# A change to a kernel

A Trainium2 kernel in raw Bass for eight cores. Each change is traced through the code before it is run; then its result is given, and at the end why.

## The inputs

From the reference program:

~~~python
D_MODEL = 1024
BATCH = 32
SEQ = 256
DEPTH = 2
DEC_BATCH = 8
DEC_SEQ = 4096
PAST_LEN = 256
GRID_W = 64
N_EVEN = (DEPTH + 1) // 2
N_ODD = DEPTH // 2
EPS = 1e-6
MLA_HEADS = 4
Q_LORA = 256
KV_LORA = 128
QK_NOPE = 128
QK_ROPE = 64
V_DIM = 128
MLA_WIDTH = MLA_HEADS * V_DIM
ROPE_THETA = 10000.0
Q_BLOCK = 128
POOL_WINDOWS = (2, 4, 8, 16)
POOL_GROUP = 128
POOL_WIDTH = len(POOL_WINDOWS) * POOL_GROUP
MIX_WIDTH_AB = MLA_WIDTH + POOL_WIDTH
SPLITS_AB = (Q_LORA, Q_LORA + KV_LORA, Q_LORA + KV_LORA + QK_ROPE,
             Q_LORA + KV_LORA + QK_ROPE + MLA_WIDTH,
             Q_LORA + KV_LORA + QK_ROPE + MLA_WIDTH + POOL_WIDTH)
IN_AB = Q_LORA + KV_LORA + QK_ROPE + MLA_WIDTH + 2 * POOL_WIDTH
CHUNK = 128
SGU_GROUPS = 4
C_WIDTH = D_MODEL
SGU_GROUP_DIM = C_WIDTH // SGU_GROUPS
IN_C = 3 * C_WIDTH
def setup_inputs(seed: int = 0) -> dict:
    key = jax.random.key(seed)
    ks = jax.random.split(key, 32)
    f32 = jnp.float32
    def nrm(k, shape, s=1.0):
        return jax.random.normal(k, shape, f32) * s
    def gain(k, shape):
        return 1.0 + 0.02 * jax.random.normal(k, shape, f32)
    D = D_MODEL
    return {
        "x_prompt": nrm(ks[0], (BATCH, SEQ, D)),
        "x_sample": nrm(ks[1], (DEC_BATCH, DEC_SEQ, D)),
        "cache_ckv": nrm(ks[2], (DEC_BATCH, N_EVEN, PAST_LEN, KV_LORA)),
        "cache_kpe": nrm(ks[3], (DEC_BATCH, N_EVEN, PAST_LEN, QK_ROPE)),
        "c": nrm(ks[4], (DEC_BATCH, D)),
        "c_ctx": nrm(ks[5], (D,)),
        "w_ada": nrm(ks[6], (DEPTH, D, 3 * D), 0.5 * D ** -0.5),
        "b_ada": nrm(ks[7], (DEPTH, 3 * D), 0.01),
        "norm_pre": gain(ks[8], (DEPTH, D)),
        "norm_post": gain(ks[9], (DEPTH, D)),
        "w_in_ap": nrm(ks[10], (N_EVEN, D, IN_AB), D ** -0.5),
        "q_norm": gain(ks[11], (N_EVEN, Q_LORA)),
        "w_uq": nrm(ks[12], (N_EVEN, Q_LORA, MLA_HEADS * (QK_NOPE + QK_ROPE)), Q_LORA ** -0.5),
        "kv_norm": gain(ks[13], (N_EVEN, KV_LORA)),
        "w_ukv": nrm(ks[14], (N_EVEN, KV_LORA, MLA_HEADS * (QK_NOPE + V_DIM)), KV_LORA ** -0.5),
        "w_pool": nrm(ks[15], (N_EVEN, len(POOL_WINDOWS), POOL_GROUP, POOL_GROUP), POOL_GROUP ** -0.5),
        "pool_scale": gain(ks[16], (N_EVEN, POOL_WIDTH)),
        "w_out_ap": nrm(ks[17], (N_EVEN, MIX_WIDTH_AB, D), MIX_WIDTH_AB ** -0.5),
        "w_in_c": nrm(ks[18], (N_ODD, D, IN_C), D ** -0.5),
        "sgu_ln_g": gain(ks[19], (N_ODD, C_WIDTH)),
        "sgu_ln_b": nrm(ks[20], (N_ODD, C_WIDTH), 0.01),
        "w_s": nrm(ks[21], (N_ODD, SGU_GROUPS, CHUNK, CHUNK), CHUNK ** -0.5),
        "b_s": gain(ks[22], (N_ODD, SGU_GROUPS, CHUNK)),
        "w_out_c": nrm(ks[23], (N_ODD, C_WIDTH, D), C_WIDTH ** -0.5),
    }
~~~

## The kernel

This version passes the check below. Parts that the changes do not touch are left out, as marked.

~~~python
import math
from contextlib import ExitStack
import numpy as np
import concourse.bass as bass
import concourse.mybir as mybir
from concourse.bass_utils import run_bass_kernel_spmd
F32 = mybir.dt.float32
BF16 = mybir.dt.bfloat16
AF = mybir.ActivationFunctionType
ALU = mybir.AluOpType
D = 1024
NCORES = 8
S_T = 4096
P_SEQ = 4
P_T = 256
PAST = 256
EPS = 1e-6
SM_SCALE = 192.0 ** -0.5
POOL_W = (2, 4, 8, 16)
QL0, KV0, KPE0, GA0, PI0, GB0 = 0, 256, 384, 448, 960, 1472
N_SB = S_T // 512
N_BLOCKS = N_SB + P_SEQ * P_T // 512
N_CACHED = (S_T + PAST) // 128
N_KEYS = N_CACHED + P_SEQ * P_T // 128
ARENA, ARENA_END = 16512, 229344
S_SLOTS = (2, 3)
def block(b):
    sample = b < N_SB
    return dict(b=b, sample=sample, j=0 if sample else 1, key0=4 * b if sample else N_CACHED + 4 * (b - N_SB))
def make_plan():
    n = dict(s0=0, s1=0, s2=0, s3=0, o=0, m=0, rs=0, sq=0, xn=0, kd=0, t=0, u=0, g=0, q=0, p=0, qt=0, st=0, ada=0, adad=0,
             unit=0, tail=0, a=0, a2=0, a3=0, v=0, vn=0, ug=0, sv=0, d=0, d2=0, h=0)
    plan = []
    rot = [0]
    def stage(k, adds=None, slot=False, **kw):
        if slot:
            sl = rot[0] % 4
            rot[0] += 1
            kw.update(sl=sl, sn=n["s%d" % sl])
            adds = dict(adds or {}, **{"s%d" % sl: 1})
        plan.append(dict(n, k=k, **kw))
        for name, by in (adds or {}).items():
            n[name] += by
        return plan[-1]
    def spots(k, last):
        return [(s["sl"], s["sn"] + 1) for s in plan if s["k"] == k][-last:]
    def norm1(b):
        stage("norm1", {"rs": 1, "sq": 4, "xn": 4}, **block(b))
    def trans1(b):
        for p in range(2):
            stage("trans1", {"t": 1}, slot=True, p=p, **block(b))
    def gates1(B):
        for p in range(2):
            stage("gate", {"g": 1}, slot=True, p=p, p_sl=(), **B)
    def pooled(b, u_sl, sb_sl):
        for p in range(2):
            stage("pool", {"p": 1}, slot=True, p=p, u_sl=u_sl[2 * b:2 * b + (3 if b + 1 < N_SB else 2)], g_sl=sb_sl[2 * b:2 * b + 2], **block(b))
    stage("setup")
    rot[0] = 2
    stage("ada0", slot=True)
    norm1(0)
    trans1(0)
    stage("ada0fin", slot=True)
    for sl, v in spots("trans1", 2):
        stage("evac1", sl=sl, sn=v - 1, p=int((sl, v) == spots("trans1", 1)[0]), **block(0))
    u_sl, sb_sl = [], []
    for b in range(N_BLOCKS):
        B = block(b)
        stage("prefetch1", **B)
        t_sl = spots("trans1", 2)
        for p in range(2):
            stage("k", {"rs": 1, "sq": 4, "kd": 1}, slot=True, p=p, t_sl=t_sl, **B)
        if b == 0:
            gates1(B)
            stage("foldq", slot=True)
            for p in range(4):
                stage("foldu", slot=True, p=p)
        for p in range(2):
            stage("u", {"u": 1}, slot=True, p=p, fold_sl=spots("foldu", 4), **B)
        u_sl = spots("u", 2 * N_BLOCKS)
        if b + 1 < N_BLOCKS:
            norm1(b + 1)
        if b:
            gates1(B)
        stage("qt", {"qt": 1}, slot=True, **B)
        if b == 0:
            stage("cache", slot=True)
        if b:
            pooled(b - 1, u_sl, sb_sl)
        p_sl = spots("pool", 2)
        for p in range(2, 4):
            stage("gate", {"g": 1}, slot=True, p=p, p_sl=spots("pool", 2), **B)
            sb_sl.append(spots("gate", 1)[0])
        if b + 1 < N_BLOCKS:
            trans1(b + 1)
        else:
            pooled(b, u_sl, sb_sl)
        for p in range(3):
            stage("q", {"q": 1}, slot=True, p=p, qt_sl=spots("qt", 1), fold_sl=spots("foldq", 1), **B)
        stage("store1", {"st": 1}, sa_sl=spots("gate", 4)[:2], q_sl=spots("q", 3), p_sl=p_sl, **B)
    stage("end1", p_sl=spots("pool", 2), q_sl=spots("q", 3))
    s_slots = (rot[0] % 4, (rot[0] + 1) % 4)
    assert s_slots == S_SLOTS, s_slots
# ... lines 104 to 111 left out
    def scores(f):
        if f < len(flat):
            i, u, jk = flat[f]
            sl = s_slots[f % 2]
            stage("s", {"s%d" % sl: 1}, f=f, i=i, jk=jk, sl=sl, sn=n["s%d" % sl], first=jk == 0 and u["hp"] == 0 and u["seq"] == 0,
                  hp=u["hp"] if u["sample"] else jk, **{k: u[k] for k in ("b", "sample", "seq", "key0")})
    def tail(f):
        for k, i, u, h, fin in later.pop(f, []):
            stage(k, {"m": 1}, i=i, h=h, **u)
            if fin:
                stage("store2", {"tail": 1}, **u)
                if u["b"] + 2 < N_SB:
                    stage("load2", **block(u["b"] + 2))
# ... lines 125 to 131 left out
        last = jk == u["steps"] - 1
# ... lines 133 to 152 left out
    def out1(b, t, o_end=0, m_end=0):
        stage("a", {"rs": 1, "sq": 1, "a": 1}, slot=True, t=t, o_end=o_end, m_end=m_end, **block(b))
        return plan[-1]
    def out2(s):
        stage("a2", {"rs": 1, "sq": 1, "a2": 1}, psl=s["sl"], psn=s["sn"], prs=s["rs"], t=s["t"], **block(s["b"]))
        return plan[-1]
    def out3(s):
        stage("a3", {"a3": 1}, prs=s["rs"], t=s["t"], **block(s["b"]))
    def fin1(b, t):
        stage("d", {"rs": 1, "sq": 1, "d": 1}, slot=True, t=t, **block(b))
        return plan[-1]
    def fin2(s):
        stage("d2", {"d2": 1}, psl=s["sl"], psn=s["sn"], prs=s["rs"], t=s["t"], **block(s["b"]))
    def trans3(b):
        for p in range(2):
            stage("trans3", {"h": 1}, slot=True, p=p, **block(b))
    def trans3t(t):
        stage("trans3t", slot=True, t=t, **block(0))
        return [(plan[-1]["sl"], plan[-1]["sn"] + 1)]
    def vals(b, t, t_sl=None):
        stage("v", {"rs": 1, "v": 1}, slot=True, t=t, t_sl=t_sl or spots("trans3", 2), **block(b))
        return plan[-1]
    def vnorm(s):
        stage("vn", {"vn": 1}, prs=s["rs"], t=s["t"], pv=s["v"], **block(s["b"]))
    def ug(b, c):
        stage("ug", {"ug": 1}, slot=True, c=c, **block(b))
    def sv(b, c):
        stage("sv", {"sv": 1}, slot=True, c=c, **block(b))
# ... lines 181 to 267 left out
def build_program():
    nc = bass.Bass("TRN2", target_bir_lowering=False)
    def din(name, shape):
        return nc.dram_tensor(name, list(shape), F32, kind="ExternalInput").ap()
    def dout(name, shape):
        return nc.dram_tensor(name, list(shape), F32, kind="ExternalOutput").ap()
    xs = din("xs", [S_T, D])
    xp = din("xp", [P_SEQ * P_T, D])
    cckv = din("cckv", [PAST, 128])
    ckpe = din("ckpe", [PAST, 64])
    condT = din("condT", [128, 8, 2])
    w_ada0s = din("w_ada0s", [D, D])
# ... lines 280 to 313 left out
    q_d = nc.dram_tensor("q_d", [N_BLOCKS, 128, 6, 512], BF16, kind="Internal").ap()
    sa_d = nc.dram_tensor("sa_d", [N_BLOCKS, 128, 4, 512], F32, kind="Internal").ap()
    mix_d = nc.dram_tensor("mix_d", [N_BLOCKS, 128, 8, 512], BF16, kind="Internal").ap()
    gp_d = nc.dram_tensor("gp_d", [2, 2, D], F32, kind="Internal").ap()
    sc_d = nc.dram_tensor("sc_d", [2, D], F32, kind="Internal").ap()
    with ExitStack() as es:
        where = [ARENA]
        def at(name, shape, dt):
            size = int(np.prod(shape[1:])) * (4 if dt == F32 else 2)
            t = nc.alloc_sbuf_tensor_at("sb_" + name, list(shape), dt, offset=where[0])
            where[0] += -(-size // 32) * 32
            return t
        ident = at("ident", [128, 128], BF16)
# ... lines 327 to 340 left out
        Gc = [at("Gc%d" % l, [128, 8, 2], F32) for l in range(2)]
        Sc = [mod0[:, 0], mod1[:, 1]]
# ... lines 343 to 347 left out
        ms = at("ms", [128, 8, 4], F32)
        epsd = at("epsd", [128, 8, 4], F32)
        rstd = at("rstd", [128, 8, 4], F32)
# ... lines 351 to 355 left out
        ckv_aug = at("ckv_aug", [128, N_KEYS, 130], BF16)
        kpeT = at("kpeT", [128, N_KEYS * 128], BF16)
        phase1 = where[0]
        x1 = at("x1", [128, 8, D], F32)
        xn = at("xn", [128, 4, D], BF16)
        hT = at("hT", [128, 8, 512], BF16)
        W_k = at("W_k", [128, 8, 448], BF16)
        W_g = at("W_g", [128, 8, 1024], BF16)
        W_u = at("W_u", [128, 8, 512], BF16)
        W_q = at("W_q", [128, 2, 6, 128], BF16)
        junk1 = at("junk1", [128, 2, D], BF16)
# ... lines 367 to 375 left out
        stage0 = where[0]
# ... lines 377 to 379 left out
        where[0] = stage0
        ada_f0 = at("ada_f0", [128, 8, D], F32)
        where[0] = stage0 + 36864
        temps = where[0]
        where[0] = phase1 + 40960
        ada_r = at("ada_r", [128, D], F32)
        where[0] = temps
# ... lines 387 to 389 left out
        ropeT = at("ropeT", [128, 2, 512], F32)
        ropeK = at("ropeK", [128, 4, 128], F32)
        qt = at("qt", [128, 2, 2, 512], F32)
        end1 = where[0]
        where[0] = rope0
        qpp = at("qpp", [128, 2, 2, 512], BF16)
        where[0] = temps
        W_piT = at("W_piT", [128, 4, D], BF16)
        W_pool = at("W_pool", [128, 4, 128], BF16)
        W_uqT = at("W_uqT", [128, 4, 256], BF16)
        W_ukT = at("W_ukT", [128, 4, 128], BF16)
        W_pef = at("W_pef", [128, 2, 2, 128], F32)
        where[0] = end1 - 8192
        sc0 = at("sc0", [128, 2, D], F32)
        where[0] = phase1 + 16384
        ada_f1 = at("ada_f1", [128, 4, D], F32)
        where[0] = phase1 + 32768 + 8192 + 8192 + 7168
        ada_f2 = at("ada_f2", [128, 4, D], F32)
        ada_j0 = at("ada_j0", [128, 2, D], BF16)
        ada_p = [ada_f2[:, 0], ada_f2[:, 1], ada_f1[:, 0], ada_f1[:, 1]] + [ada_f0[:, 2 * i] for i in range(4)]
        ada_d = [ada_f2[:, 2], ada_f2[:, 3], ada_f1[:, 2], ada_f1[:, 3]] + [ada_f0[:, 2 * i + 1] for i in range(4)]
        where[0] = phase1
        q2 = at("q2", [128, 2, 6, 512], BF16)
        sa2 = at("sa2", [128, 2, 4, 512], F32)
        where[0] = phase1 + 32768
        PT = at("PT", [128, 4, D], BF16)
        where[0] = phase1 + 40960
# ... lines 417 to 428 left out
        where[0] = ARENA_END - 81920 - 4096
# ... lines 430 to 436 left out
        where[0] = early3
# ... lines 438 to 441 left out
        where[0] = base
# ... lines 443 to 460 left out
        SL = [es.enter_context(nc.psum_tensor("ps_%d" % i, [128, 1024], F32)) for i in range(4)]
        SLb = [s[:].bitcast(BF16) for s in SL]
# ... lines 463 to 466 left out
        def sem(name):
            return es.enter_context(nc.semaphore("s_" + name))
        full = [sem("full%d" % i) for i in range(4)]
        free = [sem("free%d" % i) for i in range(4)]
        full_o, free_o, full_m, free_m = sem("full_o"), sem("free_o"), sem("full_m"), sem("free_m")
        cond_in, small_in, pef_in, ident_in, foldq_in, foldu_in = sem("cond_in"), sem("small_in"), sem("pef_in"), sem("ident_in"), sem("foldq_in"), sem("foldu_in")
        wk_in, wga_in, wg_in, cache_in, wuv_in, ws_in = sem("wk_in"), sem("wga_in"), sem("wg_in"), sem("cache_in"), sem("wuv_in"), sem("ws_in")
        bands_in, w_out_in, w_inc_in, w_outc_in = sem("bands_in"), sem("w_out_in"), sem("w_inc_in"), sem("w_outc_in")
        adap_in, adad_in = [sem("adap_in%d" % i) for i in range(8)], [sem("adad_in%d" % i) for i in range(8)]
        adap_done, mods_ok, ident2_in = sem("adap_done"), sem("mods_ok"), sem("ident2_in")
        sct_ok, mod0_ok = sem("sct_ok"), sem("mod0_ok")
        x_in = [sem("x_in%d" % i) for i in range(2)]
        ropeT_in, ropeK_in = sem("ropeT_in"), sem("ropeK_in")
        sq_ok, rstd_ok, eps_ok, dve_step = sem("sq_ok"), sem("rstd_ok"), sem("eps_ok"), sem("dve_step")
        xn_ok, kd_ok, q_ok, w_ok = sem("xn_ok"), sem("kd_ok"), sem("q_ok"), sem("w_ok")
        kv_out = sem("kv_out")
        mixp_out = sem("mixp_out")
        qpp_out, qpp_in = sem("qpp_out"), sem("qpp_in")
# ... lines 485 to 495 left out
        plan, total = make_plan()
# ... lines 497 to 500 left out
        w_outc_v = w_out_c.rearrange("(k p) n -> p k n", p=128)
        def rows(b, t0, nt, src, dst=False):
            r0 = b * 512 + t0 * 128 if b < N_SB else (b - N_SB) * 512 + t0 * 128
            ap = (xs if b < N_SB else xp) if src == "x" else (ys if b < N_SB else yp)
            return ap[r0:r0 + nt * 128, :].rearrange("(t p) c -> p t c", p=128)
        def key_tile(a, t):
            return (a["key0"] + t) * 128
        def O_acc(n_, width=129):
            return O_bank[n_ // 3][:, (n_ % 3) * 130:(n_ % 3) * 130 + width]
        def sync_program():
            e = nc.sync
            for a in plan:
# ... lines 513 to 516 left out
                elif k == "ada0":
                    for i in range(8):
                        e.dma_start(out=ada_p[i], in_=w_ada0s[i * 128:(i + 1) * 128, :]).then_inc(adap_in[i], 16)
                        e.dma_start(out=ada_d[i], in_=w_ada0b[i]).then_inc(adad_in[i], 16)
                    e.wait_ge(sct_ok, 3)
                    e.dma_start(out=sc_d.rearrange("j c -> (j c)").unsqueeze(0), in_=sc0[0:1].rearrange("p j c -> p (j c)")).then_inc(sc_out, 16)
                    e.dma_start(out=W_pef[:], in_=w_qpe[:]).then_inc(pef_in, 16)
                    e.dma_start(out=ropeK[:], in_=rope_k[0:512].rearrange("(t p) c -> p t c", p=128)).then_inc(ropeK_in, 16)
                    e.dma_start(out=ropeT[:], in_=rope_t[:, :, 0:512]).then_inc(ropeT_in, 16)
                    e.wait_ge(foldu_in, 32)
                    for t in range(4):
                        e.dma_start(out=x1[:, 4 + t, :], in_=rows(1, t, 1, "x")[:, 0, :]).then_inc(x_in[1], 16)
                elif k == "prefetch1":
                    b = a["b"]
                    if b + 2 < N_BLOCKS:
                        e.wait_ge(xn_ok, 4 * (b + 1))
                        for t in range(4):
                            e.dma_start(out=x1[:, (b % 2) * 4 + t, :], in_=rows(b + 2, t, 1, "x")[:, 0, :]).then_inc(x_in[b % 2], 16)
                    if b + 1 < N_SB:
                        e.wait_ge(kd_ok, 2 * (b + 1))
                        e.dma_start(out=ropeK[:], in_=rope_k[(b + 1) * 512:(b + 2) * 512].rearrange("(t p) c -> p t c", p=128)).then_inc(ropeK_in, 16)
                    if b >= N_SB:
                        r0 = (b - N_SB) * 512
                        e.wait_ge(kd_ok, 2 * (b + 1))
                        e.dma_start(out=nckv[r0:r0 + 512].rearrange("(t p) c -> p t c", p=128), in_=ckv_f[:]).then_inc(kv_out, 16)
                        e.dma_start(out=nkpe[r0:r0 + 512].rearrange("(t p) c -> p t c", p=128), in_=kpe_f[:]).then_inc(kv_out, 16)
                elif k == "store1":
                    b = a["b"]
# ... lines 545 to 554 left out
                    if a["sample"]:
                        e.wait_ge(q_ok, 2 * (b + 1))
                        e.dma_start(out=q_d[b, :, 0:4], in_=qb[:, b % 2, 0:4]).then_inc(q_out[b % 2], 16)
                    for h in range(4):
                        pe_d = q_d[b, (h % 2) * 64:(h % 2 + 1) * 64, 4 + h // 2].rearrange("(f i) c -> i f c", f=2)
                        e.dma_start(out=pe_d, in_=qb[32 * h:32 * h + 32, b % 2, 4:6]).then_inc(q_out[b % 2] if a["sample"] else qpp_out, 16)
                    if b + 1 < N_SB:
                        e.dma_start(out=ropeT[:], in_=rope_t[:, :, (b + 1) * 512:(b + 2) * 512]).then_inc(ropeT_in, 16)
                    if b == N_BLOCKS - 2:
                        e.wait_ge(xn_ok, 4 * N_BLOCKS)
                        e.wait_ge(q_out[0], 80)
                        e.wait_ge(sa_out[0], 16)
                        e.dma_start(out=q2[:, 0], in_=q_d[0]).then_inc(q2_in[0], 16)
# ... lines 568 to 645 left out
        def tensor_program():
            e = nc.tensor
            def over_k(out, lhs, rhs, last):
                for kk in range(8):
                    ins = e.matmul(out, lhs(kk), rhs(kk), start=kk == 0, stop=kk == 7)
                if last is not None:
                    ins.then_inc(last)
            for a in plan:
# ... lines 654 to 678 left out
                elif k == "foldu":
                    if a["p"] == 0:
                        e.wait_ge(foldu_in, 32)
                    for i in range(2):
                        c0 = (2 * a["p"] + i) * 128
                        for g in range(4):
                            ins = e.matmul(S[:, i * 512 + g * 128: i * 512 + (g + 1) * 128], W_piT[:, g, c0:c0 + 128], W_pool[:, g, :],
                                           start=True, stop=True)
                    ins.then_inc(done)
                elif k == "trans1":
                    if a["b"] == 0:
                        e.wait_ge(ident_in, 16)
                    e.wait_ge(xn_ok, 4 * (a["b"] + 1))
                    for c in range(4):
                        for t in range(4):
                            ins = e.transpose(Sb[:, (c * 4 + t) * 128:(c * 4 + t + 1) * 128],
                                              xn[:, t, (4 * a["p"] + c) * 128:(4 * a["p"] + c + 1) * 128], ident[:])
                    ins.then_inc(done)
                elif k == "k":
                    if a["b"] == 0:
                        e.wait_ge(wk_in, 128)
                    for sl, v in a["t_sl"]:
                        e.wait_ge(free[sl], v)
                    for i in range(2):
                        t = 2 * a["p"] + i
                        over_k(S[:, i * 512:i * 512 + 448], lambda kk: hT[:, kk, t * 128:(t + 1) * 128], lambda kk: W_k[:, kk, :],
                               done if i else None)
                elif k == "u":
                    if a["u"] == 0:
                        for sl, v in a["fold_sl"]:
# ... lines 709 to 802 left out
                elif k == "pv":
# ... lines 804 to 806 left out
                    P_ = PT[:, a["f"] % 4]
# ... lines 808 to 894 left out
        def scalar_program():
            e = nc.scalar
            def square(out, src, scale, sq, col):
                if sq >= 2:
                    e.wait_ge(sq_ok, sq - 1)
                e.activation(out=out, in_=src, func=AF.Square, scale=scale, accum_out=col).then_inc(sq_ok)
            for a in plan:
                k = a["k"]
                r = a["rs"] % 8
                if k == "setup":
                    for dst, src in ((badac0, b_ada0), (badac1, b_ada1), (nprec, npre_c), (npostc, npost_c), (qnc, qnorm_c), (lngc, ln_gc),
                                     (lnbc, ln_bc), (psc, pscale_c)):
                        e.dma_start(out=dst[:], in_=src[:]).then_inc(small_in, 16)
                    e.dma_start(out=kvn_bc[:], in_=kvn.partition_broadcast(128)).then_inc(small_in, 16)
                    e.dma_start(out=id2[:], in_=id2_d[:]).then_inc(ident2_in, 16)
                    for t in range(4):
                        e.dma_start(out=x1[:, t, :], in_=rows(0, t, 1, "x")[:, 0, :]).then_inc(x_in[0], 16)
                    e.wait_ge(cond_in, 32)
                    e.activation(out=scT[:], in_=condc[:], func=AF.Silu).then_inc(sct_ok)
                    for j in range(2):
                        e.activation(out=sc0[:, j], in_=sc0[:, j], func=AF.Silu).then_inc(sct_ok)
                elif k == "norm1":
                    p = a["b"] % 2
                    e.wait_ge(x_in[p], 64 * (a["b"] // 2 + 1))
                    for t in range(4):
                        square(junk1[:, (a["sq"] + t) % 2], x1[:, 4 * p + t, :], 1.0 / 32.0, a["sq"] + t, ms[:, r, t:t + 1])
                elif k == "ada0fin":
                    e.wait_ge(full[2], 1)
                    e.activation(out=ada_r[0:2, :], in_=SL[2][0:2, :], func=AF.Identity).then_inc(free[2])
                elif k == ("trans1" if a.get("b") else "evac1") and a["p"] == 0:
                    if a["b"] == 0:
                        e.wait_ge(mod0_ok, 1)
                    e.wait_ge(full[a["sl"]], a["sn"] + 1)
                    for c in range(4):
                        ins = e.activation(out=hT[:, c, :], in_=SLb[a["sl"]][:, c * 512:(c + 1) * 512], func=AF.Identity,
                                           scale=Gc[0][:, c, a["j"]:a["j"] + 1], bias=Sc[0][:, c, a["j"]:a["j"] + 1])
                    ins.then_inc(free[a["sl"]])
                elif k == "k":
                    e.wait_ge(full[a["sl"]], a["sn"] + 1)
                    for i in range(2):
                        for n_, (c0, w) in enumerate(((0, 256), (256, 128))):
# ... lines 936 to 938 left out
                elif k == "foldu":
                    e.wait_ge(full[a["sl"]], a["sn"] + 1)
                    e.activation(out=W_u[:, 2 * a["p"]:2 * a["p"] + 2, :].rearrange("p k c -> p (k c)"), in_=SL[a["sl"]][:],
                                 func=AF.Identity).then_inc(free[a["sl"]])
# ... lines 943 to 1001 left out
        def vector_program():
            e = nc.vector
            steps = [0]
            def step(ins):
                ins.then_inc(dve_step)
                steps[0] += 1
            def after_step():
                e.wait_ge(dve_step, steps[0])
            def modulation(i):
                e.wait_ge(sct_ok, 3)
                e.wait_ge(adad_in[i], 16)
                for j in range(2):
                    if i:
                        e.wait_ge(mods_ok, 2 * i - 1 + j)
                    e.scalar_tensor_tensor(out=ada_j0[:, j], in0=ada_d[i], scalar=1.0, in1=sc0[:, j], op0=ALU.mult, op1=ALU.mult,
                                           accum_out=mod0[:, 0, i, j:j + 1]).then_inc(mods_ok)
            for a in plan:
# ... lines 1019 to 1043 left out
                elif k == "foldq":
# ... lines 1045 to 1050 left out
                    for m in range(2):
                        ins = e.tensor_scalar(out=W_q[:, m, 4:6, :].rearrange("p h c -> p (h c)"), in0=W_pef[:, m].rearrange("p h c -> p (h c)"),
                                              scalar1=qnc[:, m:m + 1], scalar2=None, op0=ALU.mult)
                        ins.then_inc(w_ok)
                    e.wait_ge(free[sl], sn + 1)
                elif k == "norm1":
                    p, r = a["b"] % 2, a["rs"]
                    e.wait_ge(rstd_ok, r + 1)
                    for t in range(4):
                        e.tensor_scalar(out=xn[:, t, :], in0=x1[:, 4 * p + t, :], scalar1=rstd[:, r % 8, t:t + 1], scalar2=None,
                                        op0=ALU.mult).then_inc(xn_ok)
                elif k == ("trans1" if a.get("b") else "evac1") and a["p"] == 1:
                    e.wait_ge(full[sl], sn + 1)
                    for c in range(4):
                        ins = e.tensor_scalar(out=hT[:, 4 + c, :], in0=Sb[:, c * 512:(c + 1) * 512], scalar1=Gc[0][:, 4 + c, a["j"]:a["j"] + 1],
                                              scalar2=Sc[0][:, 4 + c, a["j"]:a["j"] + 1], op0=ALU.mult, op1=ALU.add)
                    ins.then_inc(free[sl])
                elif k == "k":
                    p, r = a["p"], a["rs"]
                    sample = a["sample"]
                    if p == 0 and a["b"] == N_SB + 1:
                        e.wait_ge(kv_out, 32)
                    e.wait_ge(rstd_ok, r + 1)
                    for i in range(2):
                        t = 2 * p + i
# ... lines 1076 to 1082 left out
                    if sample:
                        if p == 0:
                            e.wait_ge(ropeK_in, 16 * (a["b"] + 1))
                        C, R = ropeK[:, 2 * p:2 * p + 2, 0:64], ropeK[:, 2 * p:2 * p + 2, 64:128]
# ... lines 1087 to 1292 left out
        def gpsimd_program():
            e = nc.gpsimd
            def root(src, r, w):
                e.tensor_scalar(out=epsd[:, r % 8, 0:w], in0=src, scalar1=EPS, scalar2=None, op0=ALU.add).then_inc(eps_ok)
                e.wait_ge(eps_ok, r + 2)
                e.tensor_tensor(out=rstd[:, r % 8, 0:w], in0=epsd[:, r % 8, 0:w], in1=mhalf[:, 0:w], op=ALU.pow).then_inc(rstd_ok)
            for a in plan:
# ... lines 1300 to 1307 left out
                elif k == "ada0":
                    e.wait_ge(adap_done, 6)
                    e.wait_ge(mods_ok, 8)
                    for kk in range(8):
                        e.dma_start(out=W_g[:, kk, 0:512], in_=w_g_v[:, kk, 0:512]).then_inc(wga_in, 16)
                    e.dma_start(out=W_pool[:], in_=w_pool[:]).then_inc(foldu_in, 16)
                    e.dma_start(out=W_piT[:], in_=w_piT[:]).then_inc(foldu_in, 16)
                elif k == "norm1":
                    e.wait_ge(sq_ok, a["sq"] + 4)
                    root(ms[:, a["rs"] % 8, 0:4], a["rs"], 4)
                    if a["b"] == 0:
                        for kk in range(8):
                            e.dma_start(out=W_g[:, kk, 512:1024], in_=w_g_v[:, kk, 512:1024]).then_inc(wg_in, 16)
                        e.dma_start(out=ckv_aug[:, N_CACHED - 2:N_CACHED, 0:128], in_=cckv.rearrange("(t p) c -> p t c", p=128)).then_inc(cache_in, 16)
                        for d in range(2):
# ... lines 1323 to 1325 left out
                elif k == "k":
                    e.wait_ge(sq_ok, a["sq"] + 4)
                    root(ms[:, a["rs"] % 8, 0:4], a["rs"], 4)
                elif k == "end1":
# ... lines 1330 to 1353 left out
def _host_constants():
    ident = np.eye(128, dtype=np.float32)
    T = 512
    bands = np.zeros((128, 4, 416), np.float32)
    t = np.arange(T)
    for g, w in enumerate(POOL_W):
        lo = np.clip(t - w // 2, 0, T)
        hi = np.clip(t + w - w // 2, 0, T)
        A = np.zeros((T, T), np.float64)
# ... lines 1363 to 1375 left out
    C = np.concatenate([np.cos(ar), np.cos(ac)], axis=1)
    S = np.concatenate([np.sin(ar), np.sin(ac)], axis=1)
# ... lines 1378 to 1380 left out
_NC_CACHE = {}
def make_in_maps(x_prompt, x_sample, cache_ckv, cache_kpe, c, c_ctx, w_ada, b_ada, norm_pre, norm_post,
# ... lines 1383 to 1386 left out
    ident, bands, rope_k, rope_t = _host_constants()
# ... lines 1388 to 1421 left out
        ident=ident, id2=f(ident[:, 0:2]), bands=bands, rope_k=rope_k, rope_t=f(rope_t),
    )
    in_maps = []
    for core in range(ncores):
        cond = np.stack([c[core], c_ctx], axis=0)
        m = dict(shared)
        m["xs"] = x_sample[core]
        m["xp"] = f(x_prompt[core * p_seq:(core + 1) * p_seq].reshape(p_seq * P_T, D))
        m["cckv"] = cache_ckv[core, 0]
        m["ckpe"] = f(cache_kpe[core, 0][:, halves])
        m["cond"] = f(cond)
        m["condT"] = f(cond.reshape(2, 8, 128).transpose(2, 1, 0))
        in_maps.append(m)
    return in_maps
def assemble(outs, ncores=NCORES, p_seq=P_SEQ):
    y_sample = np.stack([outs[i]["ys"] for i in range(ncores)], axis=0).astype(np.float32)
    y_prompt = np.concatenate([outs[i]["yp"].reshape(p_seq, P_T, D) for i in range(ncores)], axis=0).astype(np.float32)
    new_ckv = np.concatenate([outs[i]["nckv"].reshape(p_seq, 1, P_T, 128) for i in range(ncores)], axis=0).astype(np.float32)
    new_kpe = np.concatenate([outs[i]["nkpe"].reshape(p_seq, 1, P_T, 64) for i in range(ncores)], axis=0).astype(np.float32)
    return (y_prompt, y_sample, new_ckv, new_kpe)
def kernel(**inputs):
    in_maps = make_in_maps(**inputs)
    if "nc" not in _NC_CACHE:
        _NC_CACHE["nc"] = build_program()
    res = run_bass_kernel_spmd(_NC_CACHE["nc"], in_maps, core_ids=list(range(NCORES)))
    return assemble(res.results)
~~~

## The check

Each version is built for the chip and then run in the instruction-level simulator with its race detector on. The run must end, and the outputs must be finite and agree with the reference within bounds. A version can fail by a data race, a semaphore race, a deadlock, NaN or inf, wrong values, a read of memory that it has not written, or a refusal by the build. The simulator fills memory that was never written with NaN and refuses most reads of bytes that still belong to an earlier tile.

## Change 1, to the kernel above

~~~diff
--- before.py
+++ after.py
@@ -44,11 +44,16 @@
         return plan[-1]
     def spots(k, last):
         return [(s["sl"], s["sn"] + 1) for s in plan if s["k"] == k][-last:]
+    sq_end = {}
     def norm1(b):
-        stage("norm1", {"rs": 1, "sq": 4, "xn": 4}, **block(b))
-    def trans1(b):
-        for p in range(2):
-            stage("trans1", {"t": 1}, slot=True, p=p, **block(b))
+        stage("norm1", {"rs": 1, "sq": 4}, **block(b))
+        sq_end[b] = n["sq"]
+        if b + 1 < N_BLOCKS:
+            stage("load1", sq_end=sq_end[b], **block(b + 1))
+    def rows1(b):
+        stage("scale1", **block(b))
+        if b + 1 < N_BLOCKS:
+            stage("loadT", **block(b + 1))
     def gates1(B):
         for p in range(2):
             stage("gate", {"g": 1}, slot=True, p=p, p_sl=(), **B)
@@ -59,17 +64,16 @@
     rot[0] = 2
     stage("ada0", slot=True)
     norm1(0)
-    trans1(0)
+    stage("scale1", **block(0))
+    stage("loadT", **block(1))
     stage("ada0fin", slot=True)
-    for sl, v in spots("trans1", 2):
-        stage("evac1", sl=sl, sn=v - 1, p=int((sl, v) == spots("trans1", 1)[0]), **block(0))
+    stage("h1", g_sl=(), **block(0))
     u_sl, sb_sl = [], []
     for b in range(N_BLOCKS):
         B = block(b)
         stage("prefetch1", **B)
-        t_sl = spots("trans1", 2)
         for p in range(2):
-            stage("k", {"rs": 1, "sq": 4, "kd": 1}, slot=True, p=p, t_sl=t_sl, **B)
+            stage("k", {"rs": 1, "sq": 4, "kd": 1}, slot=True, p=p, **B)
         if b == 0:
             gates1(B)
             stage("foldq", slot=True)
@@ -78,26 +82,35 @@
         for p in range(2):
             stage("u", {"u": 1}, slot=True, p=p, fold_sl=spots("foldu", 4), **B)
         u_sl = spots("u", 2 * N_BLOCKS)
-        if b + 1 < N_BLOCKS:
+        if b < 2:
             norm1(b + 1)
+        elif b + 1 < N_BLOCKS:
+            rows1(b + 1)
         if b:
             gates1(B)
         stage("qt", {"qt": 1}, slot=True, **B)
         if b == 0:
             stage("cache", slot=True)
+        if b < 2:
+            rows1(b + 1)
         if b:
             pooled(b - 1, u_sl, sb_sl)
+        if 1 <= b < N_BLOCKS - 2:
+            norm1(b + 2)
         p_sl = spots("pool", 2)
         for p in range(2, 4):
+            if p == 3 and b + 1 < N_BLOCKS:
+                stage("h1", **block(b + 1))
+                last = plan[-1]
             stage("gate", {"g": 1}, slot=True, p=p, p_sl=spots("pool", 2), **B)
             sb_sl.append(spots("gate", 1)[0])
         if b + 1 < N_BLOCKS:
-            trans1(b + 1)
+            last["g_sl"] = ((plan[-1]["sl"], plan[-1]["sn"] + 1),)
         else:
             pooled(b, u_sl, sb_sl)
         for p in range(3):
             stage("q", {"q": 1}, slot=True, p=p, qt_sl=spots("qt", 1), fold_sl=spots("foldq", 1), **B)
-        stage("store1", {"st": 1}, sa_sl=spots("gate", 4)[:2], q_sl=spots("q", 3), p_sl=p_sl, **B)
+        stage("store1", {"st": 1}, sa_sl=spots("gate", 4)[:2], q_sl=spots("q", 3), p_sl=p_sl, sq_end=sq_end[N_BLOCKS - 1] if b == N_BLOCKS - 2 else 0, **B)
     stage("end1", p_sl=spots("pool", 2), q_sl=spots("q", 3))
     s_slots = (rot[0] % 4, (rot[0] + 1) % 4)
     assert s_slots == S_SLOTS, s_slots
@@ -273,6 +286,8 @@
         return nc.dram_tensor(name, list(shape), F32, kind="ExternalOutput").ap()
     xs = din("xs", [S_T, D])
     xp = din("xp", [P_SEQ * P_T, D])
+    xsT = din("xsT", [D, S_T])
+    xpT = din("xpT", [D, P_SEQ * P_T])
     cckv = din("cckv", [PAST, 128])
     ckpe = din("ckpe", [PAST, 64])
     condT = din("condT", [128, 8, 2])
@@ -315,6 +330,7 @@
     sa_d = nc.dram_tensor("sa_d", [N_BLOCKS, 128, 4, 512], F32, kind="Internal").ap()
     mix_d = nc.dram_tensor("mix_d", [N_BLOCKS, 128, 8, 512], BF16, kind="Internal").ap()
     gp_d = nc.dram_tensor("gp_d", [2, 2, D], F32, kind="Internal").ap()
+    rs_d = nc.dram_tensor("rs_d", [N_BLOCKS, 512], F32, kind="Internal").ap()
     sc_d = nc.dram_tensor("sc_d", [2, D], F32, kind="Internal").ap()
     with ExitStack() as es:
         where = [ARENA]
@@ -356,8 +372,9 @@
         ckv_aug = at("ckv_aug", [128, N_KEYS, 130], BF16)
         kpeT = at("kpeT", [128, N_KEYS * 128], BF16)
         phase1 = where[0]
-        x1 = at("x1", [128, 8, D], F32)
-        xn = at("xn", [128, 4, D], BF16)
+        x1 = at("x1", [128, 4, D], F32)
+        xT = at("xT", [128, 8, 512], F32)
+        xr = at("xr", [128, 8, 512], BF16)
         hT = at("hT", [128, 8, 512], BF16)
         W_k = at("W_k", [128, 8, 448], BF16)
         W_g = at("W_g", [128, 8, 1024], BF16)
@@ -390,6 +407,8 @@
         ropeT = at("ropeT", [128, 2, 512], F32)
         ropeK = at("ropeK", [128, 4, 128], F32)
         qt = at("qt", [128, 2, 2, 512], F32)
+        qt_end = where[0]
+        rstd_bc = at("rstd_bc", [128, 512], F32)
         end1 = where[0]
         where[0] = rope0
         qpp = at("qpp", [128, 2, 2, 512], BF16)
@@ -399,15 +418,17 @@
         W_uqT = at("W_uqT", [128, 4, 256], BF16)
         W_ukT = at("W_ukT", [128, 4, 128], BF16)
         W_pef = at("W_pef", [128, 2, 2, 128], F32)
-        where[0] = end1 - 8192
+        where[0] = qt_end - 8192
         sc0 = at("sc0", [128, 2, D], F32)
-        where[0] = phase1 + 16384
-        ada_f1 = at("ada_f1", [128, 4, D], F32)
+        ada_f1 = []
+        for o in (phase1 + 45056, phase1 + 32768 + 8192 + 8192 + 7168 + 16384 + 4096, stage0 + 32768, temps + 14336):
+            where[0] = o
+            ada_f1.append(at("ada_f1%d" % len(ada_f1), [128, D], F32)[:])
         where[0] = phase1 + 32768 + 8192 + 8192 + 7168
         ada_f2 = at("ada_f2", [128, 4, D], F32)
         ada_j0 = at("ada_j0", [128, 2, D], BF16)
-        ada_p = [ada_f2[:, 0], ada_f2[:, 1], ada_f1[:, 0], ada_f1[:, 1]] + [ada_f0[:, 2 * i] for i in range(4)]
-        ada_d = [ada_f2[:, 2], ada_f2[:, 3], ada_f1[:, 2], ada_f1[:, 3]] + [ada_f0[:, 2 * i + 1] for i in range(4)]
+        ada_p = [ada_f2[:, 0], ada_f2[:, 1], ada_f1[0], ada_f1[1]] + [ada_f0[:, 2 * i] for i in range(4)]
+        ada_d = [ada_f2[:, 2], ada_f2[:, 3], ada_f1[2], ada_f1[3]] + [ada_f0[:, 2 * i + 1] for i in range(4)]
         where[0] = phase1
         q2 = at("q2", [128, 2, 6, 512], BF16)
         sa2 = at("sa2", [128, 2, 4, 512], F32)
@@ -475,10 +496,11 @@
         adap_in, adad_in = [sem("adap_in%d" % i) for i in range(8)], [sem("adad_in%d" % i) for i in range(8)]
         adap_done, mods_ok, ident2_in = sem("adap_done"), sem("mods_ok"), sem("ident2_in")
         sct_ok, mod0_ok = sem("sct_ok"), sem("mod0_ok")
-        x_in = [sem("x_in%d" % i) for i in range(2)]
+        x_in, xT_in = sem("x_in"), sem("xT_in")
+        rs_out, rs_in, xr_ok, hT_ok, hTa_ok = sem("rs_out"), sem("rs_in"), sem("xr_ok"), sem("hT_ok"), sem("hTa_ok")
         ropeT_in, ropeK_in = sem("ropeT_in"), sem("ropeK_in")
         sq_ok, rstd_ok, eps_ok, dve_step = sem("sq_ok"), sem("rstd_ok"), sem("eps_ok"), sem("dve_step")
-        xn_ok, kd_ok, q_ok, w_ok = sem("xn_ok"), sem("kd_ok"), sem("q_ok"), sem("w_ok")
+        kd_ok, q_ok, w_ok = sem("kd_ok"), sem("q_ok"), sem("w_ok")
         kv_out = sem("kv_out")
         mixp_out = sem("mixp_out")
         qpp_out, qpp_in = sem("qpp_out"), sem("qpp_in")
@@ -503,6 +525,12 @@
             r0 = b * 512 + t0 * 128 if b < N_SB else (b - N_SB) * 512 + t0 * 128
             ap = (xs if b < N_SB else xp) if src == "x" else (ys if b < N_SB else yp)
             return ap[r0:r0 + nt * 128, :].rearrange("(t p) c -> p t c", p=128)
+        def rows4(b):
+            r0 = b * 512 if b < N_SB else (b - N_SB) * 512
+            return (xs if b < N_SB else xp)[r0:r0 + 512, :].rearrange("(p t) c -> p t c", t=4)
+        def cols(b):
+            r0 = b * 512 if b < N_SB else (b - N_SB) * 512
+            return (xsT if b < N_SB else xpT)[:, r0:r0 + 512].rearrange("(k p) t -> p k t", p=128)
         def key_tile(a, t):
             return (a["key0"] + t) * 128
         def O_acc(n_, width=129):
@@ -524,14 +552,14 @@
                     e.dma_start(out=ropeK[:], in_=rope_k[0:512].rearrange("(t p) c -> p t c", p=128)).then_inc(ropeK_in, 16)
                     e.dma_start(out=ropeT[:], in_=rope_t[:, :, 0:512]).then_inc(ropeT_in, 16)
                     e.wait_ge(foldu_in, 32)
-                    for t in range(4):
-                        e.dma_start(out=x1[:, 4 + t, :], in_=rows(1, t, 1, "x")[:, 0, :]).then_inc(x_in[1], 16)
+                elif k == "load1":
+                    e.wait_ge(sq_ok, a["sq_end"])
+                    e.dma_start(out=x1[:], in_=rows4(a["b"])).then_inc(x_in, 16)
+                elif k == "loadT":
+                    e.wait_ge(xr_ok, 8 * a["b"])
+                    e.dma_start(out=xT[:], in_=cols(a["b"])).then_inc(xT_in, 16)
                 elif k == "prefetch1":
                     b = a["b"]
-                    if b + 2 < N_BLOCKS:
-                        e.wait_ge(xn_ok, 4 * (b + 1))
-                        for t in range(4):
-                            e.dma_start(out=x1[:, (b % 2) * 4 + t, :], in_=rows(b + 2, t, 1, "x")[:, 0, :]).then_inc(x_in[b % 2], 16)
                     if b + 1 < N_SB:
                         e.wait_ge(kd_ok, 2 * (b + 1))
                         e.dma_start(out=ropeK[:], in_=rope_k[(b + 1) * 512:(b + 2) * 512].rearrange("(t p) c -> p t c", p=128)).then_inc(ropeK_in, 16)
@@ -561,7 +589,8 @@
                     if b + 1 < N_SB:
                         e.dma_start(out=ropeT[:], in_=rope_t[:, :, (b + 1) * 512:(b + 2) * 512]).then_inc(ropeT_in, 16)
                     if b == N_BLOCKS - 2:
-                        e.wait_ge(xn_ok, 4 * N_BLOCKS)
+                        e.wait_ge(sq_ok, a["sq_end"])
+                        e.wait_ge(xr_ok, 8 * N_BLOCKS)
                         e.wait_ge(q_out[0], 80)
                         e.wait_ge(sa_out[0], 16)
                         e.dma_start(out=q2[:, 0], in_=q_d[0]).then_inc(q2_in[0], 16)
@@ -685,24 +714,18 @@
                             ins = e.matmul(S[:, i * 512 + g * 128: i * 512 + (g + 1) * 128], W_piT[:, g, c0:c0 + 128], W_pool[:, g, :],
                                            start=True, stop=True)
                     ins.then_inc(done)
-                elif k == "trans1":
-                    if a["b"] == 0:
-                        e.wait_ge(ident_in, 16)
-                    e.wait_ge(xn_ok, 4 * (a["b"] + 1))
-                    for c in range(4):
-                        for t in range(4):
-                            ins = e.transpose(Sb[:, (c * 4 + t) * 128:(c * 4 + t + 1) * 128],
-                                              xn[:, t, (4 * a["p"] + c) * 128:(4 * a["p"] + c + 1) * 128], ident[:])
-                    ins.then_inc(done)
                 elif k == "k":
                     if a["b"] == 0:
                         e.wait_ge(wk_in, 128)
-                    for sl, v in a["t_sl"]:
-                        e.wait_ge(free[sl], v)
                     for i in range(2):
                         t = 2 * a["p"] + i
-                        over_k(S[:, i * 512:i * 512 + 448], lambda kk: hT[:, kk, t * 128:(t + 1) * 128], lambda kk: W_k[:, kk, :],
-                               done if i else None)
+                        for kk in range(8):
+                            if t == 0 and kk < 6:
+                                e.wait_ge(hT_ok, 6 * a["b"] + kk + 1)
+                            elif t == 0:
+                                e.wait_ge(hTa_ok, 2 * a["b"] + kk - 5)
+                            ins = e.matmul(S[:, i * 512:i * 512 + 448], hT[:, kk, t * 128:(t + 1) * 128], W_k[:, kk, :], start=kk == 0, stop=kk == 7)
+                    ins.then_inc(done)
                 elif k == "u":
                     if a["u"] == 0:
                         for sl, v in a["fold_sl"]:
@@ -907,28 +930,28 @@
                         e.dma_start(out=dst[:], in_=src[:]).then_inc(small_in, 16)
                     e.dma_start(out=kvn_bc[:], in_=kvn.partition_broadcast(128)).then_inc(small_in, 16)
                     e.dma_start(out=id2[:], in_=id2_d[:]).then_inc(ident2_in, 16)
-                    for t in range(4):
-                        e.dma_start(out=x1[:, t, :], in_=rows(0, t, 1, "x")[:, 0, :]).then_inc(x_in[0], 16)
+                    e.dma_start(out=x1[:], in_=rows4(0)).then_inc(x_in, 16)
+                    e.dma_start(out=xT[:], in_=cols(0)).then_inc(xT_in, 16)
                     e.wait_ge(cond_in, 32)
                     e.activation(out=scT[:], in_=condc[:], func=AF.Silu).then_inc(sct_ok)
                     for j in range(2):
                         e.activation(out=sc0[:, j], in_=sc0[:, j], func=AF.Silu).then_inc(sct_ok)
                 elif k == "norm1":
-                    p = a["b"] % 2
-                    e.wait_ge(x_in[p], 64 * (a["b"] // 2 + 1))
+                    e.wait_ge(x_in, 16 * (a["b"] + 1))
                     for t in range(4):
-                        square(junk1[:, (a["sq"] + t) % 2], x1[:, 4 * p + t, :], 1.0 / 32.0, a["sq"] + t, ms[:, r, t:t + 1])
+                        square(junk1[:, (a["sq"] + t) % 2], x1[:, t, :], 1.0 / 32.0, a["sq"] + t, ms[:, r, t:t + 1])
                 elif k == "ada0fin":
                     e.wait_ge(full[2], 1)
                     e.activation(out=ada_r[0:2, :], in_=SL[2][0:2, :], func=AF.Identity).then_inc(free[2])
-                elif k == ("trans1" if a.get("b") else "evac1") and a["p"] == 0:
+                elif k == "h1":
                     if a["b"] == 0:
                         e.wait_ge(mod0_ok, 1)
-                    e.wait_ge(full[a["sl"]], a["sn"] + 1)
-                    for c in range(4):
-                        ins = e.activation(out=hT[:, c, :], in_=SLb[a["sl"]][:, c * 512:(c + 1) * 512], func=AF.Identity,
-                                           scale=Gc[0][:, c, a["j"]:a["j"] + 1], bias=Sc[0][:, c, a["j"]:a["j"] + 1])
-                    ins.then_inc(free[a["sl"]])
+                    for sl, v in a["g_sl"]:
+                        e.wait_ge(full[sl], v)
+                    e.wait_ge(xr_ok, 8 * (a["b"] + 1))
+                    for c in range(6, 8):
+                        e.activation(out=hT[:, c, :], in_=xr[:, c, :], func=AF.Identity, scale=Gc[0][:, c, a["j"]:a["j"] + 1],
+                                     bias=Sc[0][:, c, a["j"]:a["j"] + 1]).then_inc(hTa_ok)
                 elif k == "k":
                     e.wait_ge(full[a["sl"]], a["sn"] + 1)
                     for i in range(2):
@@ -1053,18 +1076,21 @@
                                               scalar1=qnc[:, m:m + 1], scalar2=None, op0=ALU.mult)
                         ins.then_inc(w_ok)
                     e.wait_ge(free[sl], sn + 1)
-                elif k == "norm1":
-                    p, r = a["b"] % 2, a["rs"]
-                    e.wait_ge(rstd_ok, r + 1)
-                    for t in range(4):
-                        e.tensor_scalar(out=xn[:, t, :], in0=x1[:, 4 * p + t, :], scalar1=rstd[:, r % 8, t:t + 1], scalar2=None,
-                                        op0=ALU.mult).then_inc(xn_ok)
-                elif k == ("trans1" if a.get("b") else "evac1") and a["p"] == 1:
-                    e.wait_ge(full[sl], sn + 1)
-                    for c in range(4):
-                        ins = e.tensor_scalar(out=hT[:, 4 + c, :], in0=Sb[:, c * 512:(c + 1) * 512], scalar1=Gc[0][:, 4 + c, a["j"]:a["j"] + 1],
-                                              scalar2=Sc[0][:, 4 + c, a["j"]:a["j"] + 1], op0=ALU.mult, op1=ALU.add)
-                    ins.then_inc(free[sl])
+                elif k == "scale1":
+                    e.wait_ge(xT_in, 16 * (a["b"] + 1))
+                    e.wait_ge(rs_in, 16 * (a["b"] + 1))
+                    if a["b"]:
+                        e.wait_ge(hTa_ok, 2 * a["b"])
+                        e.wait_ge(hT_ok, 6 * a["b"])
+                    for c in (6, 7, 0, 1, 2, 3, 4, 5):
+                        e.tensor_tensor(out=xr[:, c, :], in0=xT[:, c, :], in1=rstd_bc[:], op=ALU.mult).then_inc(xr_ok)
+                elif k == "h1":
+                    for sl2, v in a["g_sl"]:
+                        e.wait_ge(full[sl2], v)
+                    e.wait_ge(xr_ok, 8 * (a["b"] + 1))
+                    for c in range(6):
+                        e.tensor_scalar(out=hT[:, c, :], in0=xr[:, c, :], scalar1=Gc[0][:, c, a["j"]:a["j"] + 1],
+                                        scalar2=Sc[0][:, c, a["j"]:a["j"] + 1], op0=ALU.mult, op1=ALU.add).then_inc(hT_ok)
                 elif k == "k":
                     p, r = a["p"], a["rs"]
                     sample = a["sample"]
@@ -1315,6 +1341,12 @@
                 elif k == "norm1":
                     e.wait_ge(sq_ok, a["sq"] + 4)
                     root(ms[:, a["rs"] % 8, 0:4], a["rs"], 4)
+                    e.wait_ge(rstd_ok, a["rs"] + 1)
+                    e.dma_start(out=rs_d[a["b"]].rearrange("(p t) -> p t", t=4), in_=rstd[:, a["rs"] % 8, 0:4]).then_inc(rs_out, 16)
+                    e.wait_ge(rs_out, 16 * (a["b"] + 1))
+                    if a["b"]:
+                        e.wait_ge(xr_ok, 8 * a["b"])
+                    e.dma_start(out=rstd_bc[:], in_=rs_d[a["b"]:a["b"] + 1].partition_broadcast(128)).then_inc(rs_in, 16)
                     if a["b"] == 0:
                         for kk in range(8):
                             e.dma_start(out=W_g[:, kk, 512:1024], in_=w_g_v[:, kk, 512:1024]).then_inc(wg_in, 16)
@@ -1427,6 +1459,8 @@
         m = dict(shared)
         m["xs"] = x_sample[core]
         m["xp"] = f(x_prompt[core * p_seq:(core + 1) * p_seq].reshape(p_seq * P_T, D))
+        m["xsT"] = f(m["xs"].T)
+        m["xpT"] = f(m["xp"].T)
         m["cckv"] = cache_ckv[core, 0]
         m["ckpe"] = f(cache_kpe[core, 0][:, halves])
         m["cond"] = f(cond)
~~~

### Trace

1. The hunks in order.
- make_plan: `norm1` drops `xn` and appends `load1`. `rows1` makes `scale1` and `loadT`. `trans1`/`evac1` go, `h1` comes, and `store1` carries `sq_end`.
- Inputs: `xsT`, `xpT`, and internal `rs_d`.
- SBUF: `x1` is halved, `xT` and `xr` replace the rest of `x1` and `xn`, `rstd_bc` is added, `sc0` is placed from `qt_end`, and `ada_f1` becomes four pieces.
- Semaphores: one `x_in`, plus `xT_in`, `rs_out`, `rs_in`, `xr_ok`, `hT_ok`, `hTa_ok`. `xn_ok` goes.
- Sync: `load1`, `loadT`, and new waits before `q2`.
- Tensor: the `trans1` branch goes with its `ident_in` wait. `k` waits per chunk.
- Scalar and vector: `scale1` and `h1` replace the scaling and the PSUM evacuation.
- GpSimd: `rstd` goes through `rs_d` into `rstd_bc`.
- Host: the transposed inputs.

2. Layout from `phase1`. `x1` is 4·1024·4 = 16384, `xT` 8·512·4 = 16384, `xr` 8192, so `hT` stays at 40960. `W_k` is at 49152, `W_g` at 56320, `W_u` at 72704, ending at 80896. Nothing after moves until `rstd_bc` adds 2048 after `qt`. `sc0` stays exactly on `qt`, 8192 bytes. The total cannot be formed because lines 367 to 375, 377 to 379 and 387 to 389 are left out.

3. The `ada_f1` pieces.
- Piece 0 is 45056..49152, the upper half of `hT`, beside `ada_r` at 40960..45056.
- Piece 1 is 32768+8192+8192+7168+16384+4096 = 76800..80896, the upper half of `W_u`. `ada_j0` ends at 76800, so they touch without overlap.
- Piece 2 is `stage0`+32768..36864, between `ada_f0` and `temps`.
- Piece 3 is `temps`+14336..18432. `W_piT` 8192 + `W_pool` 1024 + `W_uqT` 2048 + `W_ukT` 1024 + `W_pef` 2048 = 14336, so it starts where `W_pef` ends.

Does piece 3 meet `ropeT` or `ropeK`? Their DMAs wait for `sct_ok`, not for the modulation that reads `ada_d[3]`. Where `ropeT` starts depends on left-out lines 387 to 389, so this stays open.

4. The early `xT` load by scalar goes to 16384..32768, where `ada_f1` used to lie. That array has moved, so no second writer is there. `h1` of block 0 overwrites `ada_r` and piece 0. Scalar waits `mod0_ok`. Piece 0 is a PE operand of `ada0`, whose `full[2]` scalar awaited in `ada0fin`. Vector's own `ada0fin` body is left out.

5. Norm coverage with N_BLOCKS = 10. Before the loop, block 0. Trip b=0 gives `norm1(1)`. Trip 1 gives `norm1(2)` and `norm1(3)`. Trips 2 to 7 give 4 to 9. `scale1` is 0, then 1 (trip 0), 2 (trip 1), 3 (trip 2), up to 9 (trip 8). Every `scale1(b)` follows `norm1(b)` in the plan.

6. Row order. `rows4` uses `(p t) c`, so `x1[p,t]` is row 4p+t. `rs_d[b]` is written through `(p t) -> p t`, so element 4p+t is that row's `rstd`. `cols` puts row r in column r. The multiplication pairs the same token on both sides, and `hT[:, kk]` keeps channel kk·128+p. The values agree.

7. Buffers reused across blocks.
- `x1`: `load1(b+1)` waits `sq_end[b]`, the count including `norm1(b)`'s four squares. Block 0 gives 4.
- `xT`: `loadT(b)` waits `xr_ok` 8b; b=3 gives 24, all of `scale1(0..2)`.
- `rstd_bc`: the GpSimd DMA waits `xr_ok` 8b before overwriting it.
- `xr`: `scale1(b)` waits `hTa_ok` 2b and `hT_ok` 6b, both readers of the previous block.

Each holds for the first, middle and last block.

8. Semaphore arithmetic. `x_in`: load b+1 is issued only after the squares that needed load b, so counts do not mix. `xT_in` and `rs_in` are ordered the same way through `xr_ok`. `rs_out` is awaited immediately. The Trainium skill's DMA page says a dependent DMA must wait for the earlier one's full increment, and `e.wait_ge(rs_out, 16 * (a["b"] + 1))` does that for the DRAM round trip. The source `rstd` is guarded by `rstd_ok`.

9. `k` reads. For b=2, t=0: kk=0 waits `hT_ok` 13, kk=5 waits 18, kk=6 waits `hTa_ok` 5, kk=7 waits 6. Vector writes 0..5 in that order, scalar 6 and 7. Later t, gates, `u` and `qt` follow on the same PE queue.

10. Can `h1(b+1)` overwrite `hT` too early, or deadlock? `last["g_sl"]` names gate p=3, which stands after `h1`. Its `full` comes from the block's last visible consumer of `hT`, and the skill's TensorE page says matmuls start and complete in program order. For b≥1 the slot order ends u0,u1,g0,g1,qt,pool0,pool1,g2,g3: the previous user of g3's slot is `qt`, evacuated before `h1`. For b=0 it is u1. The pool slots named in `p_sl` also stand earlier. No cycle is seen.

11. Sync order. Trip 1: `prefetch1` needs `kd_ok` 4, `load1(3)` needs norm 2's squares, `loadT(3)` needs 24, `load1(4)` needs norm 3. Each producer precedes its wait in the plan. At trip 8 the `q2` wait needs `xr_ok` 80, from `scale1(9)` in that same trip, and `sq_end[9]` from trip 7. `q2`+`sa2` span 28672 bytes, inside `x1`+`xT`, so those two waits cover the readers.

12. Slot rotation. Twenty `trans1` slots vanish; 20 mod 4 = 0, so `S_SLOTS` still asserts. `ada0` remains slot 2, matching the hard-coded `SL[2]`; `ada0fin` moves from 1 to 3. Its PE and vector bodies are left out, though the generic slot fields are available.

13. Removed waits. `xn_ok` and `free` of `trans1` are replaced. `e.wait_ge(ident_in, 16)` goes without a printed replacement. Does another PE stage read `ident` first? The cache and phase-three transposes lie in left-out lines, as would any wait of their own. If none is there, `ident`'s load and its first read may be unordered. This is a real risk, not established by printed lines.

14. Operands. `tensor_tensor` takes two SBUF inputs starting at partition 0, bf16 out. The scales are fp32 `[P,1]` columns. GpSimd touches no PSUM. The `partition_broadcast` of a `[1, 512]` view resembles the one used for `kvn`, whose shape is not printed.

15. Weighing. The printed dependencies close for every new buffer. The riskiest new access is `h1` writing `hT` though it stands in the plan ahead of the last gate, closed by `for sl, v in a["g_sl"]` on the last gate. The dropped `ident_in` wait is the main danger and would show as a data race; piece 3 beside the rope tables comes second. Neither follows from printed lines, so a narrow pass is expected.

Verdict before the run: it passes the check (chance of passing: 55 in 100).

### Result

The version passed the check. It also gave the right result on a Trainium2 chip.

## Why change 1 passed

A near version failed with a data race:

~~~text
RaceCondition: Single-core race (core 0)
WRITE(sb_x1_74) without proper synchronization with prior op WRITE(sb_x1_74) that updates s_x_in to 80, but this WRITE only waited on s_x_in >= 64. Both are SDMA packets (numbered per (queue, engine) ring, over the whole run, in the order their producers registered them): prior is packets on HWDGE queue of SP (qSPDynamicHW) engines 0,1,2,3,4,5,6,7,8,9,10,11,12,13,14,15 (#37 on engine 0); current is packets on HWDGE queue of SP (qSPDynamicHW) engines 0,1,2,3,4,5,6,7,8,9,10,11,12,13,14,15 (#46 on engine 0): same ring (engine 0), but no packet from #37 up to (not including) #46 carries DMB or WB, [cut]
[cut]
~~~

From that version to this one:

~~~diff
--- before.py
+++ after.py
@@ -49,4 +49,6 @@
         stage("norm1", {"rs": 1, "sq": 4}, **block(b))
         sq_end[b] = n["sq"]
+        if b + 1 < N_BLOCKS:
+            stage("load1", sq_end=sq_end[b], **block(b + 1))
     def rows1(b):
         stage("scale1", **block(b))
@@ -63,5 +65,4 @@
     stage("ada0", slot=True)
     norm1(0)
-    stage("load1", sq_end=sq_end[0], **block(1))
     stage("scale1", **block(0))
     stage("loadT", **block(1))
@@ -71,6 +72,4 @@
     for b in range(N_BLOCKS):
         B = block(b)
-        if 2 <= b < N_BLOCKS - 2:
-            stage("load1", sq_end=sq_end[b + 1], **block(b + 2))
         stage("prefetch1", **B)
         for p in range(2):
@@ -86,5 +85,4 @@
         if b < 2:
             norm1(b + 1)
-            stage("load1", sq_end=sq_end[b + 1], **block(b + 2))
         elif b + 1 < N_BLOCKS:
             rows1(b + 1)
@@ -100,6 +98,4 @@
         if 1 <= b < N_BLOCKS - 2:
             norm1(b + 2)
-            if b == 1:
-                stage("load1", sq_end=sq_end[3], **block(4))
         p_sl = spots("pool", 2)
         for p in range(2, 4):
~~~

The place most easily broken is the single row buffer `x1`, which every block now reloads. It holds because `norm1(b)` itself appends `stage("load1", sq_end=sq_end[b], **block(b + 1))`, so each later block is loaded exactly once. Sync then waits `e.wait_ge(sq_ok, a["sq_end"])`, and the squares it counts waited `e.wait_ge(x_in, 16 * (a["b"] + 1))`. A load of block b+1 therefore follows the landing of load b and its readers.

The near version wrote the loads out by hand, and two of them meet. In trip 1, `if b == 1:` emits the load of block 4 with `sq_end[3]`. At the top of trip 2, `stage("load1", sq_end=sq_end[b + 1], **block(b + 2))` emits block 4 again, also with `sq_end[3]`. Those squares prove only `x_in` at 64, the count after four loads (blocks 0 to 3). The first load of block 4 raises it to 80, and the second write waited for no more than 64, which is exactly the message's pair.

The deciding rule is in the message and in the Trainium skill's DMA page: issue order on one queue does not order a DMA after an earlier DMA's write of the same bytes, so the later one needs the earlier one's completion. The page speaks of a read after a write; the message reports two writes.

The trace in hindsight. One sentence of step 11 is false: for `prefetch1` the producer does not precede its wait in the plan, since `kd_ok` 4 comes from the two `k` stages of trip 1, which stand after `stage("prefetch1", **B)`. This does no harm, because those stages need nothing that sync issues behind that wait. Steps 7 and 8 decided it: `load1` waits for the squares that needed the previous load, so the counts in `x_in` do not mix. They take one load per block for granted, as the printed `norm1` gives it, without naming a doubled load as the risk that the near version shows.

Steps 3, 4, 12 and 13 rested partly on left-out lines. The pass closes for this check the doubts about `ada_f1` piece 3 beside the rope tables and about the dropped `e.wait_ge(ident_in, 16)`. The chip result agrees with the pass but alone does not show that those accesses are ordered.

To carry over. When a double-buffered load becomes single-buffered and its issue points are spread over a prologue and a loop, list the block number that each trip loads, and check that none appears twice and that each wait implies the previous load's completion count.
